# A change to a kernel

A Trainium2 kernel in raw Bass. Each change is traced through the code before it is run; then its result is given, and at the end why.

## The inputs

From the reference program:

~~~python
D_MODEL = 1024
BATCH = 1
SEQ = 512
DEPTH = 2
N_A = DEPTH // 2
N_B = DEPTH - N_A
N_HEADS = 16
HEAD_DIM = D_MODEL // N_HEADS
CONV_W = 31
FFN_DIM = 2816
FFN_CONV_W = 3
PLE_DIM = 256
Q_BLOCK = 128
LN_EPS = 1e-5
DN_ALPHA = (2.0 * DEPTH) ** 0.25
DN_BETA = (8.0 * DEPTH) ** -0.25
D_MIX = D_MODEL
GLA_HEADS = 4
GLA_DK = 64
GLA_DV = 128
GLA_WIDTH = GLA_HEADS * GLA_DV
GLA_KEY_WIDTH = GLA_HEADS * GLA_DK
GLA_GATE_RANK = 16
GLA_GATE_TEMP = 16.0
GLA_CHUNK = 64
MLA_HEADS = 4
MLA_NOPE = 128
MLA_ROPE = 64
MLA_QK = MLA_NOPE + MLA_ROPE
MLA_DV = 128
MLA_WIDTH = MLA_HEADS * MLA_DV
MLA_Q_RANK = 256
MLA_KV_RANK = 128
ROPE_THETA = 10000.0
EPS = 1e-6
IN_SPLITS = (GLA_KEY_WIDTH, GLA_KEY_WIDTH, GLA_WIDTH, GLA_GATE_RANK, GLA_WIDTH,
             MLA_Q_RANK, MLA_KV_RANK, MLA_ROPE, MLA_WIDTH)
D_IN = sum(IN_SPLITS)
_drawn_inputs = setup_inputs
def setup_inputs(seed=0):
    out = dict(first_inputs(seed))
    for name, value in second_inputs(seed + 1).items():
        if name != "x":
            out[name + "_2"] = value
    return out
def setup_inputs(seed=0):
    import zlib
    import numpy as np
    out = dict(_drawn_inputs(seed))
    spreads = {}
    factors = {'a_pw1_b': 4.223,
     'a_dw_b': 3.973,
     'a_ln_g': 7.214,
     'a_ln_b': 8.0,
     'ffn_conv_b': 6.864,
     'b_gla_gate_2': 8.0,
     'gla_norm_g_2': 4.676,
     'mla_q_norm_g_2': 8.0,
     'mla_kv_norm_g_2': 8.0,
     'q_head_g_2': 8.0,
     'k_head_g_2': 8.0}
    for name, (base, spread) in spreads.items():
        noise = np.random.default_rng([zlib.crc32(name.encode()), seed]).standard_normal(out[name].shape)
        drawn = base * np.exp(spread * noise) if base else spread * noise
        out[name] = __import__('jax').numpy.asarray(drawn.astype(out[name].dtype))
    for name, factor in factors.items():
        out[name] = (out[name] * factor).astype(out[name].dtype)
    return out
~~~

## The kernel

This version passes the check below. Parts that the changes do not touch are left out, as marked.

~~~python
from contextlib import ExitStack
import concourse.bass as bass
from concourse import mybir
ALU = mybir.AluOpType
ACT = mybir.ActivationFunctionType
AX = mybir.AxisListType
F32 = mybir.dt.float32
FR = mybir.dt.float32r
BF = mybir.dt.bfloat16
I32 = mybir.dt.int32
S = 512
D = 1024
KD = 8
FT = 22
NU = 8
# ... lines 16 to 21 left out
LNEXP = 6
def grouped(mat, nk, cols, g):
    out = []
    for c0 in range(0, len(cols), g):
        out += [(mat, k, c) for k in range(nk) for c in cols[c0:c0 + g]]
    return out
# ... lines 28 to 32 left out
def weight_order():
    o = []
    def align():
        while len(o) % 4:
            o.append(None)
    for f in range(8):
        o.extend([("pw1", k, f) for k in range(KD)] + [("pw1", k, 8 + f) for k in range(KD)])
    o += grouped("pw2", KD, list(range(8)), 4)
    for layer in range(2):
        if layer == 1:
            o += grouped("wq", KD, list(range(8)), 4)
            o += grouped("wk", KD, list(range(8)), 4)
            align()
            for half in range(2):
                o += [("wv", k, 4 * half + c) for k in range(KD) for c in range(4)]
            o += grouped("wo", KD, list(range(8)), 1)
        for f0 in range(0, 8, 4):
            o += grouped(f"pg{layer}", KD, list(range(f0, f0 + 4)), 4)
            o += grouped(f"pp{layer}", 2, list(range(f0, f0 + 4)), 1)
        o += ffn_order(layer)
        o += grouped(f"down{layer}", FT, list(range(8)), 1)
# ... lines 54 to 68 stand in the diff
def param_order():
    o = [("b1", 16), ("dww", 8 * TAPS), ("dwb", 8), ("lng", 8), ("lnb", 8), ("b2", 8)]
    for i in range(2):
        o += [(f"mixg{i}", 8), (f"mixb{i}", 8), (f"fcw{i}", 3 * FT), (f"fcb{i}", FT),
              (f"fg{i}", 8), (f"fb{i}", 8), (f"ng{i}", 8), (f"bgg{i}", 2), (f"glag{i}", 1),
              (f"mqg{i}", 2), (f"mkvg{i}", 1), (f"qgn{i}", 1), (f"qga{i}", 1), (f"qgb{i}", 1),
              (f"kgn{i}", 1), (f"kga{i}", 1), (f"kgb{i}", 1)]
    at, n = {}, 0
    for name, w in o:
        at[name] = n
# ... lines 79 to 87 stand in the diff
        self.count = {}
    def put(self, eng, fn, *deps, inc=True, sem=None, by=1):
        sem = sem or eng
        tok = None
        if inc:
            self.count[sem] = self.count.get(sem, 0) + by
            tok = (sem, self.count[sem])
        self.items[eng].append((fn, flat(deps), sem if inc else None, by))
        return tok
    def last(self):
        return [(e, self.count[e]) for e in ("pe", "act", "dve", "pool") if e in self.count]
    def emit(self, eng, e, sems):
        seen = {}
        for fn, deps, sem, by in self.items[eng]:
            for s, v in deps:
                if seen.get(s, 0) < v:
# ... lines 104 to 122 left out
    def __init__(self, t, free=()):
        self.t = t
        self.free = list(free)
def build(nc, a, out):
# ... lines 127 to 131 left out
    def sb(stack, name, shape, dt=F32):
        return stack.enter_context(nc.sbuf_tensor(name, shape, dt))
    with ctx:
        bank = [Buf(ctx.enter_context(nc.psum_tensor(f"bank{i}", [128, 512], F32))) for i in range(8)]
# ... lines 136 to 142 left out
        X = sb(ctx, "X", [128, KD, S])
        XH = sb(ctx, "XH", [128, KD, S], FR)
        XL = sb(ctx, "XL", [128, KD, S], FR)
# ... lines 146 to 148 left out
        st = sb(ctx, "st", [128, 64])
        def C(name, rows=slice(0, 128)):
            o, n = CONST[name]
            return cst[rows, o:o + n]
        def P(name, j=0, rows=slice(0, 128)):
            return prm[rows, par[name] + j:par[name] + j + 1]
        def act(o, i, f, *deps, bias=None, scale=None, accum=None):
            kw = {}
            if bias is not None:
                kw["bias"] = bias
            if scale is not None:
                kw["scale"] = scale
            if accum is not None:
                kw["accum_out"] = accum
            return q.put("act", lambda e: e.activation(o, i, f, **kw), *deps)
        def stt(o, i0, s, i1, op0, op1, *deps):
            return q.put("dve", lambda e: e.scalar_tensor_tensor(out=o, in0=i0, scalar=s, in1=i1,
                                                                  op0=op0, op1=op1), *deps)
        def tt(o, i0, i1, op, *deps, eng="dve"):
            return q.put(eng, lambda e: e.tensor_tensor(o, i0, i1, op), *deps)
        def ts(o, i0, s1, s2, op0, op1, *deps, eng="dve"):
            if op1 is None:
                return q.put(eng, lambda e: e.tensor_scalar(o, i0, s1, None, op0), *deps)
            return q.put(eng, lambda e: e.tensor_scalar(o, i0, s1, s2, op0, op1), *deps)
        def cp(o, i, *deps, eng="dve"):
            return q.put(eng, lambda e: e.tensor_copy(o, i), *deps)
        def table(n):
            q.put("act", lambda e: e.add_instruction(mybir.InstLoadActFuncSet(
                name=nc.get_next_instruction_name(), engine=mybir.EngineType.Activation, act_func_set_id=n)), inc=False)
        def mm(o, l, r, start, stop, *deps, inc=False):
            return q.put("pe", lambda e: e.matmul(o, l, r, start=start, stop=stop, skip_group_check=True),
                         *deps, inc=inc)
        def dma(sem, o, i, *deps, eng="sp"):
            return q.put(eng, lambda e: e.dma_start(o, i), *deps, sem=sem, by=16)
        def split(h, l, x, *deps, hi="act"):
            if hi == "act":
                t = act(h, x, ACT.Copy, *deps)
            else:
                t = cp(h, x, *deps)
            return tt(l, x, h.bitcast(F32), ALU.subtract, t, *deps)
# ... lines 189 to 210 left out
        def take(what, n=1):
            while order[state["pos"]] is None:
                skip()
            p = state["pos"]
            assert order[p] == what, (order[p], what)
            u, j = p // NU, p % NU
            assert j + n <= NU
            if j == 0 or u >= state["made"]:
                ensure(u)
            state["pos"] += n
            s = u % SLOTS
            ends = state["pos"] % NU == 0
            return (wh[s].t[:, j * 128:(j + n) * 128], wl[s][:, j * 128:(j + n) * 128], ready[u], ends, wh[s])
        def skip():
# ... lines 225 to 228 left out
            if state["pos"] % NU == 0:
                wh[(p // NU) % SLOTS].free = [("pe", q.count["pe"])]
        chains = []
        def step():
            if chains:
                c = chains.pop(0)
                try:
                    next(c)
                    chains.append(c)
                except StopIteration:
                    pass
# ... lines 240 to 254 stand in the diff
                        slot.free = [t]
                    if last:
                        toks.append(t)
                if (k + 1) * len(cols) % 4 == 0:
                    step()
            return toks
        nb = [0]
        def banks(n, pool=6):
# ... lines 263 to 273 stand in the diff
            for k in range(nk):
                h, l, wd, ends, slot = take((mat, k, c0), 4)
                xh, xl, dep = lhs(k)
                for i, b in enumerate(bb):
                    ts_ = slice(i * 128, (i + 1) * 128)
                    last = k == nk - 1
                    mm(b.t[:, :], xh[:, ts_], h, k == 0, False, wd, dep, b.free if k == 0 else None)
                    mm(b.t[:, :], xl[:, ts_], h, False, False)
                    t = mm(b.t[:, :], xh[:, ts_], l, False, last, inc=last or (ends and i == 3))
                    if last:
                        toks.append(t)
                if ends:
                    slot.free = [t]
                step()
            return toks
        class Ring:
# ... lines 290 to 292 left out
            def get(self):
                self.n += 1
                return self.b[(self.n - 1) % len(self.b)]
        tmp = Ring(ctx, "tmp", 4, [128, S])
        sqr = Ring(ctx, "sqr", 2, [128, S])
# ... lines 298 to 301 left out
        class Stats:
# ... lines 303 to 305 left out
            def add(self, x, dep):
# ... lines 307 to 319 left out
            def rows(self):
# ... lines 321 to 326 left out
            def done(self, n, eps):
# ... lines 328 to 337 left out
                tr = q.put("pool", lambda e: e.tensor_tensor(r, v, C("mhalf")[:, 0:4], ALU.pow), t1, t_c)
# ... lines 339 to 345 left out
                if self.c:
                    t3 = stt(nm, m, -1.0, r, ALU.mult, ALU.mult, tr)
                    db = tmp.get()
                    t4 = tt(db.t[:, :].rearrange("p (j n) -> p j n", j=4), idb,
# ... lines 350 to 367 left out
        xa = lambda f: X[:, f, :]
        xh = lambda f: XH[:, f, :]
        xl = lambda f: XL[:, f, :]
        ph = ExitStack()
# ... lines 372 to 393 left out
        def make_diags(f):
            got = []
# ... lines 396 to 486 left out
        def ffn(layer, xt, over):
# ... lines 488 to 499 left out
            for f0 in range(0, 8, 4):
                cols = list(range(f0, f0 + 4))
# ... lines 502 to 539 left out
            def evac(c, b, t):
# ... lines 541 to 550 left out
        ph = ExitStack()
        Q = sb(ph, "Q", [128, KD, S])
        K = sb(ph, "K", [128, KD, S])
        pair = {n: Ring(ph, n, 2, [128, S], FR, over) for n in ("qh", "ql", "kh", "kl")}
# ... lines 555 to 557 left out
        def evac_qk(dst, scale, toks):
            def evac(c, b, t):
# ... lines 560 to 565 left out
        for half in range(2):
            bb = banks(4)
# ... lines 568 to 609 left out
        def sb_soft(h, bs, zt):
            m, sh, sl = mr.get(), shr.get(), slr.get()
            tm = []
# ... lines 613 to 646 left out
        def sb_out(h, am, te):
            hp, r = h // 2, slice(64 * (h % 2), 64 * (h % 2) + 64)
            ob = bank[6 + hp % 2]
# ... lines 650 to 665 left out
        to = []
# ... lines 667 to 681 left out
        to = to[1::2]
# ... lines 683 to 694 left out
        ph = ExitStack()
# ... lines 696 to 698 left out
        def rope_tables():
            ang, rr, kk = sqr.get(), acc_s, acc_q
            posi = rr.t[:, :].bitcast(I32)
            t = dma("d_pos", posi, a["pos"].partition_broadcast(128), rr.free)
            yield
            yield
            t = cp(ang.t[:, :], posi, t, ang.free)
            t = ts(ang.t[:, :], ang.t[:, :], C("invf"), None, ALU.mult, None, t)
            magic = 12582912.0
            p1, p2, p3 = 6.28125, 0.0019340515136718750, 1.2556659146679e-06
            for dst, quarter, shift in ((sinT, 0.0, 0.0), (cosT, 0.25, 1.5707963267948966)):
                t1 = ts(kk.t[:, :], ang.t[:, :], 0.15915494309189535, quarter, ALU.mult, ALU.add, t, kk.free)
                t1 = ts(kk.t[:, :], kk.t[:, :], magic, None, ALU.add, None, t1)
                yield
                t1 = ts(kk.t[:, :], kk.t[:, :], -magic, None, ALU.add, None, t1)
                t1 = stt(rr.t[:, :], kk.t[:, :], -p1, ang.t[:, :], ALU.mult, ALU.add, t1)
                yield
                t1 = stt(rr.t[:, :], kk.t[:, :], -p2, rr.t[:, :], ALU.mult, ALU.add, t1)
                t1 = stt(rr.t[:, :], kk.t[:, :], -p3, rr.t[:, :], ALU.mult, ALU.add, t1)
                yield
                if shift:
                    t1 = ts(rr.t[:, :], rr.t[:, :], shift, None, ALU.add, None, t1)
                t1 = ts(rr.t[:, :], rr.t[:, :], 3.1415925, -3.1415925, ALU.min, ALU.max, t1)
                t = t2 = act(dst[:, :], rr.t[:, :], ACT.Sin, t1, over)
                kk.free = [t1]
                yield
            rr.free = [t2]
            t1 = ts(sinT[:, :], sinT[:, :], C("sgn"), None, ALU.mult, None, t2)
            ang.free = [t1]
            t_rope.append(t1)
        R128 = slice(0, 128)
        wgu = sb(ph, "wgu", [128, 256])
        gq = sb(ph, "gq", [128, 2, S])
        gk = sb(ph, "gk", [128, 2, S])
        gv = sb(ph, "gv", [128, 4, S])
        gates = sb(ph, "gates", [128, 8, S])
        lab = sb(ph, "lab", [128, 2, S])
        eb = sb(ph, "eb", [128, 2, S])
        PT = sb(ph, "PT", [128, 4, S])
        ket = PT[:, 0:2, :].rearrange("p a (b n) -> p (a b) n", b=2)
        atm = [PT[:, 2 + i, :] for i in range(2)]
        stt_ = sb(ph, "states", [128, 2, 8, 128])
        cq = sb(ph, "cq", [128, 2, S])
        ckv = sb(ph, "ckv", [128, S])
        kpa = sb(ph, "kpa", [128, S])
        kpb = sb(ph, "kpb", [128, S])
        cqh, cql, ckh, ckl = XH[:, 4:6, :], XL[:, 4:6, :], XH[:, 6, :], XL[:, 6, :]
        qr, kr = eb, kpb
# ... lines 747 to 779 stand in the diff
            s = Stats(centred=False)
            for f in range(KD):
                s.add(xa(f), xt[f])
            tprev = ("pe", q.count["pe"])
            s.done(D, 1e-6)
            ht = []
            for f in range(KD):
                u = tmp.get()
                t = stt(u.t[:, :], xa(f), P("ng" + L, f), bank[6].t[:, :], ALU.mult, ALU.mult, s.ta, u.free)
                t1 = split(xh(f), xl(f), u.t[:, :], t, tprev, xt[f])
                u.free = [t1]
                ht.append(t1)
            bank[6].free = [t]
            rh = lambda k: (xh(k), xl(k), ht[k])
            fl = over if layer == 0 else q.last()
            atf = [[q.put("dve", lambda e, i=i: e.memset(atm[i], 0.0), fl)] for i in range(2)]
            lrb = tmp.get()
            lr = lrb.t
            got = {}
            def to_sbuf(dst):
                def evac(c, b, t):
                    t = act(dst(c), b[:, :], ACT.Copy, t, fl)
                    got[c] = t
                    return t
                return evac
            def evac0(c, b, t):
                if c == 0:
                    act(kpa[0:64, :], b[0:64, :], ACT.Copy, t, fl)
                    t1 = act(kpa[64:128, :], b[0:64, :], ACT.Copy, t, fl)
                    t2 = cp(lr[64:80, :], b[64:80, :], t, t1, lrb.free)
                    for r0, r1 in ((0, 32), (32, 0), (64, 32), (96, 0)):
                        t2 = cp(kpb[r0:r0 + 32, :], b[r1:r1 + 32, :], t, t1, fl)
                    got[c] = [t1, t2]
# ... lines 813 to 828 stand in the diff
                t = mm(b.t[:, :], wgu[64:80, i * 128:(i + 1) * 128], lr[64:80, :], True, True, got[0], t_wgu,
                       b.free, inc=True)
                lrb.free = [t]
                u, v = tmp.get(), tmp.get()
                t = ts(u.t[:, :], b.t[:, :], P("bgg" + L, i), None, ALU.add, None, t, u.free)
                b.free = [t]
                t = stt(v.t[:, :], u.t[:, :], -1.0, u.t[:, :], ALU.mult, ALU.min, t, v.free)
                t = act(v.t[:, :], v.t[:, :], ACT.Exp, t)
                t = act(v.t[:, :], v.t[:, :], ACT.Ln, t, bias=1.0)
                t = stt(u.t[:, :], u.t[:, :], 0.0, v.t[:, :], ALU.min, ALU.subtract, t)
                v.free = [t]
                t = q.put("dve", lambda e, i=i, u=u: e.tensor_tensor_scan(
                    lab[:, i, :], C("scan"), u.t[:, :], 0.0, ALU.mult, ALU.add), t, fl)
                u.free = [t]
                tb[i] = t
                teb[i] = act(eb[:, i, :], lab[:, i, :], ACT.Exp, t, fl, scale=0.0625)
                yield
            def low_rank():
# ... lines 847 to 864 stand in the diff
            chains.append(forget(1))
            chains.append(low_rank())
            bb = banks(4)
            tgv = []
            for i, t in enumerate(token_major("in" + L, KD, 8, bb, rh)):
                t = act(gv[:, i, :], bb[i].t[:, :], ACT.Copy, t, fl)
                bb[i].free = [t]
                tgv.append(t)
# ... lines 873 to 880 stand in the diff
                u, v = tmp.get(), tmp.get()
                t = act(u.t[:, :], lab[:, i, :], ACT.Exp, tb[i], u.free, scale=-0.0625)
                lc = lab[:, i, :].rearrange("p (c n) -> p c n", c=8)
                bl = lc[:, :, 63:64].broadcast_to([128, 8, 64])
                t2 = tt(v.t[:, :].rearrange("p (c n) -> p c n", c=8), bl, lc, ALU.subtract, tb[i], v.free)
                t2 = act(v.t[:, :], v.t[:, :], ACT.Exp, t2, scale=0.0625)
                t2 = tt(v.t[:, :], v.t[:, :], gk[:, i, :], ALU.mult, t2, got[6 + i])
# ... lines 888 to 908 stand in the diff
                           b.free if p == 0 else None, inc=p == 3)
                ta_ = []
                for p in range(4):
# ... lines 912 to 923 stand in the diff
                       b.free if p == 0 else None)
                for n in range(8):
                    c = slice(n * 64, n * 64 + 64)
                    t = mm(b.t[:, c], stt_[r, i, n, :], gq[r, i, c], False, n == 7, tst[i], inc=n == 7)
# ... lines 928 to 948 stand in the diff
                    t = mm(b.t[:, c:c + 256], ket[r, m // 2, i * 128:(i + 1) * 128],
                           gv[r, m // 2, i * 256:(i + 1) * 256], True, True, tke[i], tgv, b.free, inc=True)
# ... lines 951 to 990 stand in the diff
            def evac_q(c, b, t):
                dst = qraw[c] if c < 4 else (lab[:, c - 4, :] if c < 6 else rb[:, c - 6, :])
# ... lines 993 to 1004 stand in the diff
            def evac_k(c, b, t):
                t = act(kraw[c], b[:, :], ACT.Copy, t, tla)
                got[("k", c)] = t
                return t
            rk = lambda k: (ckh, ckl, tck)
            linear("ukv" + L, 1, list(range(4)), 4, rk, evac_k)
            def rope(dst, xa_, xb_, ga, gb, deps, free):
                u, v = tmp.get(), tmp.get()
                t1 = stt(u.t[:, :], xa_, ga, cosT[:, :], ALU.mult, ALU.mult, deps, u.free, t_rope)
                t2 = stt(v.t[:, :], xb_, gb, sinT[:, :], ALU.mult, ALU.mult, deps, v.free)
                t3 = tt(dst, u.t[:, :], v.t[:, :], ALU.add, t1, t2, free)
                u.free = [t3]
                v.free = [t3]
                return t3
            tkr = rope(kr[:, :], kpa[:, :], kpb[:, :], P("kga" + L), P("kgb" + L), got[0], fl)
            tqr = [rope(qr[:, i, :], lab[:, i, :], rb[:, i, :], P("qga" + L), P("qgb" + L),
                        [got[("q", 4 + i)], got[("q", 6 + i)]], tla) for i in range(2)]
# ... lines 1022 to 1051 stand in the diff
                t = act(gv[:, i, :], bb[i].t[:, :], ACT.Copy, t, tla)
# ... lines 1053 to 1059 stand in the diff
            def att_scores(j):
# ... lines 1061 to 1067 stand in the diff
                c = 3 * j
                nm, sumr, rc = (sm[:, c + i_:c + i_ + 1] for i_ in range(3))
                t = q.put("dve", lambda e: e.reduce_max(nm, b.t[:, 0:n], AX.X, negate=True), t, fl)
                p = tmp.get()
                t = act(p.t[:, 0:n], b.t[:, 0:n], ACT.Exp, t, p.free, bias=nm, accum=sumr)
                b.free = [t]
                t = q.put("dve", lambda e: e.reciprocal(rc, sumr), t)
                pp[j] = (p, ts(p.t[:, 0:n], p.t[:, 0:n], rc, None, ALU.mult, None, t))
            def att_turn(j):
# ... lines 1077 to 1083 stand in the diff
                p.free = [t1]
                t = act(PT[:, 0:qb + 1, qs], b.t[:, 0:n].rearrange("p (k n) -> p k n", n=128), ACT.Copy, t1, ptf)
                b.free = [t]
                tpt[h].append(t)
            def att_out(h):
                b = bank[6 + h % 2]
                for kb in range(4):
                    t = mm(b.t[:, kb * 128:S], gv[:, kb, h * 128:(h + 1) * 128], PT[:, kb, kb * 128:S], kb == 0, kb == 3,
                           tpt[h], tmv, b.free if kb == 0 else None, inc=kb == 3)
                u = tmp.get()
                tu = tt(u.t[:, :], b.t[:, :], gates[:, 4 + h, :], ALU.mult, t, got[16 + h], u.free)
                b.free = [tu]
                mt[4 + h] = split(xh(4 + h), xl(4 + h), u.t[:, :], tu, ("pe", q.count["pe"]))
                u.free = [mt[4 + h]]
                return [t]
            for j in range(16 + 3):
                if j < 16:
                    att_scores(j)
                if j >= 6 and j % 4 == 2:
# ... lines 1103 to 1116 stand in the diff
        sems = {n: ctx.enter_context(nc.semaphore("s_" + n)) for n in names}
        block = ctx.enter_context(nc.Block())
        @block.sync
        def _(e):
            q.emit("sp", e, sems)
            e.wait_ge(sems["d_o"], q.count["d_o"])
        @block.tensor
        def _(e):
            q.emit("pe", e, sems)
        @block.scalar
        def _(e):
            q.emit("act", e, sems)
        @block.vector
        def _(e):
            q.emit("dve", e, sems)
        @block.gpsimd
        def _(e):
            q.emit("pool", e, sems)
def lay_out(x):
# ... lines 1136 to 1161 left out
    at, npar = param_order()
    pr = np.zeros((128, npar), np.float32)
    def put(name, v):
        v = v.reshape(-1, 128).T
        pr[:, at[name]:at[name] + v.shape[1]] = v
# ... lines 1167 to 1191 left out
    return {"wstream": ws, "params": pr, "xt": turn(f["x"][0], KD),
            "pt": np.stack([turn(f["p"][i, 0], 2) for i in range(2)]),
            "pos": np.ascontiguousarray(f["positions_2"]), "wgu": np.ascontiguousarray(f["w_gla_gate_up_2"])}
def constants():
    import numpy as np
    c = np.zeros((128, NCONST), np.float32)
    def put(name, v):
        o, n = CONST[name]
        c[:, o:o + n] = v
    i, j = np.meshgrid(np.arange(128), np.arange(128), indexing="ij")
    put("ident", i == j)
    put("ones", 1.0)
    put("tri", np.where(i >= j, -1.0, 0.0))
    put("msb", np.where(i >= j, NEG, 0.0))
    put("mml", np.where(j > i, NEG, 0.0))
    put("mgl", (i <= j) & (i // 64 == j // 64))
    put("scan", np.arange(512)[None, :] % 64 != 0)
    p = np.arange(128)[:, None]
    put("invf", np.float32(10000.0) ** (-(2.0 * (p % 32)).astype(np.float32) / np.float32(64)))
    put("sgn", np.where(p % 64 < 32, -1.0, 1.0))
    put("mhalf", -0.5)
    put("one", 1.0)
    put("epsr", 1e-6)
    return c
def kernel(**inputs):
    import numpy as _np
    import concourse.bacc as _bacc
    from concourse import mybir as _mybir
    from concourse.bass_utils import run_bass_kernel_spmd as _run
# ... lines 1221 to 1232 left out
~~~

## The check

Each version is built for the chip and then run in the instruction-level simulator with its race detector on. The run must end, and the outputs must be finite and agree with the reference within bounds. A version can fail by a data race, a semaphore race, a deadlock, NaN or inf, wrong values, a read of memory that it has not written, or a refusal by the build. The simulator fills memory that was never written with NaN and refuses most reads of bytes that still belong to an earlier tile. The race detector takes semaphore waits and drains, with what follows from them, as order. Queue order serves between TensorE's matmuls and transposes, except in the row-tile case below; on another engine it does not order a compute instruction's write after an earlier compute instruction's read, whatever the distance. It also counts as data races, when nothing orders them, two engines on one PSUM bank and 32-partition quadrant, reads included; two matmuls from different row tiles of one tiling mode into one bank and quadrant; and two Pool instructions in which different Q7 cores both read or both write the same 16 partitions, the cores being counted from each operand's start partition. A wait on an engine's compute instruction covers its earlier compute instructions. Most reads of SBUF or PSUM bytes last written under another tensor's name are refused, padding included.

## Change 1, to the kernel above

~~~diff
--- before.py
+++ after.py
@@ -54,15 +54,16 @@
     for layer in range(2):
         align()
         o += grouped(f"in{layer}", KD, list(range(4)), 4)
-        o += grouped(f"in{layer}", KD, list(range(12, 20)), 4)
-        align()
         o += [(f"in{layer}", k, 8 + c) for k in range(KD) for c in range(4)]
         o += grouped(f"in{layer}", KD, list(range(4, 8)), 4)
+        o += grouped(f"in{layer}", KD, list(range(12, 20)), 2)
         o += grouped(f"uq{layer}", 2, [4, 5, 6, 7, 0, 1, 2, 3], 4)
         o += grouped(f"ukv{layer}", 1, list(range(4)), 4)
         align()
         o += [(f"ukv{layer}", 0, 4 + c) for c in range(4)]
-        o += grouped(f"out{layer}", KD, list(range(8)), 4)
+        for c in range(8):
+            o += [(f"out{layer}", k, c) for k in range(4)]
+        o += [(f"out{layer}", k, c) for c0 in (0, 4) for k in range(4, KD) for c in range(c0, c0 + 4)]
     while len(o) % NU:
         o.append(None)
     return o
@@ -79,9 +80,9 @@
         n += w
     return at, n
 CONST = {"ident": (0, 128), "ones": (128, 128), "tri": (256, 128), "msb": (384, 128), "mml": (512, 128),
-         "mgl": (640, 128), "scan": (768, 512), "invf": (1280, 1), "sgn": (1281, 1), "mhalf": (1282, 8),
-         "one": (1290, 1), "epsr": (1291, 1)}
-NCONST = 1292
+         "mgl": (640, 128), "scan": (768, 512), "invf": (1280, 1), "sgn": (1281, 1), "mhalf": (1282, 16),
+         "one": (1298, 1), "epsr": (1299, 1)}
+NCONST = 1300
 class Queue:
     def __init__(self):
         self.items = {e: [] for e in ("pe", "act", "dve", "pool", "sp")}
@@ -240,15 +241,15 @@
         def drain():
             while chains:
                 step()
-        def group(mat, nk, cols, banks, rhs, n=S):
+        def group(mat, nk, cols, banks, rhs, n=S, k0=0):
             toks = []
-            for k in range(nk):
+            for k in range(k0, nk):
                 xh, xl, dep = rhs(k)
                 for c, b in zip(cols, banks):
                     h, l, wd, ends, slot = take((mat, k, c))
                     o = b.t[:, 0:n]
                     last = k == nk - 1
-                    mm(o, h, xh, k == 0, False, wd, dep, b.free if k == 0 else None)
+                    mm(o, h, xh, k == k0, False, wd, dep, b.free if k == k0 else None)
                     mm(o, h, xl, False, False)
                     t = mm(o, l, xh, False, last, inc=last or ends)
                     if ends:
@@ -263,11 +264,11 @@
             got = [bank[(nb[0] + i) % pool] for i in range(n)]
             nb[0] += n
             return got
-        def linear(mat, nk, cols, g, rhs, evac, pool=6):
+        def linear(mat, nk, cols, g, rhs, evac, pool=6, k0=0):
             for c0 in range(0, len(cols), g):
                 cc = cols[c0:c0 + g]
                 bb = banks(len(cc), pool)
-                for c, b, t in zip(cc, bb, group(mat, nk, cc, bb, rhs)):
+                for c, b, t in zip(cc, bb, group(mat, nk, cc, bb, rhs, k0=k0)):
                     b.free = [evac(c, b.t, t)]
         def token_major(mat, nk, c0, bb, lhs):
             toks = []
@@ -747,33 +748,45 @@
         rn, rb_ = [0], [0]
         krh = sb(ph, "krh", [128, 2, S])
         sm = sb(ph, "sm", [128, 64])
-        def rms_rows(norms, n, scales=(1.0, 1.0)):
+        vr = sb(ph, "vr", [128, 128])
+        def pair_take():
+            rb_[0] += 1
+            return bank[6 + rb_[0] % 2]
+        def pair_give(b, t):
+            b.free = [t]
+        def rms(norms, n, get, give, scale=1.0, diag="dve"):
             m = len(norms)
-            w = bank[6 + rb_[0] % 2]
+            w = get()
             for i, parts in enumerate(norms):
                 for k, (x, rows, dep) in enumerate(parts):
                     for j in range(4):
                         first = i + k + j == 0
                         tm = mm(w.t[:, 4 * i + j:4 * i + j + 1], x[:, j * 128:(j + 1) * 128], C("ones", rows)[:, 0:1],
                                 first, False, dep, t_c, w.free if first else None, inc=j == 3)
-            c = 16 * (rn[0] % 2)
-            v, r = st[:, 16 + c:16 + c + 4 * m], st[:, 24 + c:24 + c + 4 * m]
+            c = 32 * (rn[0] % 4)
+            v, r = vr[:, c:c + 4 * m], vr[:, c + 16:c + 16 + 4 * m]
             rn[0] += 1
-            t = ts(v, w.t[:, 0:4 * m], 1.0 / n, 1e-6, ALU.mult, ALU.add, tm)
-            w.free = [t]
+            yield
+            c = scale ** -2
+            t = ts(v, w.t[:, 0:4 * m], c / n, c * 1e-6, ALU.mult, ALU.add, tm)
+            give(w, t)
             tr = q.put("pool", lambda e: e.tensor_tensor(r, v, C("mhalf")[:, 0:4 * m], ALU.pow), t, t_c)
-            out = []
-            for i in range(m):
+            yield
+            def spread(i):
                 d = tmp.get()
-                t = stt(d.t[:, :].rearrange("p (j n) -> p j n", j=4), C("ident").unsqueeze(1).broadcast_to([128, 4, 128]),
-                        scales[i], r[:, 4 * i:4 * i + 4].unsqueeze(2).broadcast_to([128, 4, 128]), ALU.mult, ALU.mult,
-                        tr, d.free)
-                b = bank[6 + rb_[0] % 2]
-                rb_[0] += 1
+                ri = r[:, 4 * i:4 * i + 4]
+                if diag == "act":
+                    for j in range(4):
+                        t = act(d.t[:, j * 128:(j + 1) * 128], C("ident"), ACT.Copy, tr, d.free if j == 0 else None,
+                                scale=ri[:, j:j + 1])
+                else:
+                    t = tt(d.t[:, :].rearrange("p (j n) -> p j n", j=4), C("ident").unsqueeze(1).broadcast_to([128, 4, 128]),
+                           ri.unsqueeze(2).broadcast_to([128, 4, 128]), ALU.mult, tr, d.free)
+                b = get()
                 t = mm(b.t[:, :], C("ones"), d.t[:, :], True, True, t, b.free, inc=True)
                 d.free = [t]
-                out.append((b, t))
-            return out, tm
+                return b, t
+            return tm, spread
         for layer in range(2):
             L = str(layer)
             t_wgu = dma(f"d_g{layer}", wgu[64:80, :], a["wgu"][layer], over if layer == 0 else q.last())
@@ -813,16 +826,15 @@
                     return t2
                 dst = ckv[:, :] if c == 1 else cq[:, c - 2, :]
                 return to_sbuf(lambda c: dst)(c, b, t)
+            if layer == 0:
+                chains.append(rope_tables())
             linear("in" + L, KD, [0, 1, 2, 3], 4, rh, evac0)
+            drain()
+            table(LNEXP)
             def evac_gate(c, b, t):
                 t = act(gates[:, c - 12, :], b[:, :], ACT.Silu, t, fl)
                 got[c] = t
                 return t
-            if layer == 0:
-                chains.append(rope_tables())
-            linear("in" + L, KD, list(range(12, 20)), 4, rh, evac_gate)
-            drain()
-            table(LNEXP)
             tb, teb, tcn = [None, None], [None, None], {}
             def forget(i):
                 b = bank[6 + i]
@@ -847,18 +859,18 @@
                 sq = [sqr.get(), sqr.get()]
                 ps = [act(sq[k].t[:, :], cq[:, k, :], ACT.Square, got[2 + k], sq[k].free) for k in range(2)]
                 yield
-                ((rs, t),), tm = rms_rows([[(sq[k].t[:, :], R128, ps[k]) for k in range(2)]], 256)
+                tm, spread = yield from rms([[(sq[k].t[:, :], R128, ps[k]) for k in range(2)]], 256, pair_take, pair_give)
                 sq[0].free = sq[1].free = [tm]
-                yield
+                rs, t = spread(0)
                 for k in range(2):
                     t1 = tcn[k] = stt(cq[:, k, :], cq[:, k, :], P("mqg" + L, k), rs.t[:, :], ALU.mult, ALU.mult, t)
                 rs.free = [t1]
                 sq = sqr.get()
                 t = act(sq.t[:, :], ckv[:, :], ACT.Square, got[1], sq.free)
                 yield
-                ((rs, t),), tm = rms_rows([[(sq.t[:, :], R128, t)]], 128)
+                tm, spread = yield from rms([[(sq.t[:, :], R128, t)]], 128, pair_take, pair_give)
                 sq.free = [tm]
-                yield
+                rs, t = spread(0)
                 tcn[2] = stt(ckv[:, :], ckv[:, :], P("mkvg" + L), rs.t[:, :], ALU.mult, ALU.mult, t)
                 rs.free = [tcn[2]]
             chains.append(forget(0))
@@ -873,8 +885,13 @@
             linear("in" + L, KD, [4, 5, 6, 7], 4, rh,
                    to_sbuf(lambda c: gq[:, c - 4, :] if c < 6 else gk[:, c - 6, :]))
             drain()
-            tx_free = ("pe", q.count["pe"])
             mt = {}
+            gfree = [bank[i] for i in range(4, 8)]
+            def gtake():
+                return gfree.pop(0)
+            def give(b, t):
+                b.free = [t]
+                gfree.append(b)
             tqd, tki, tke, vb = [None] * 2, [None] * 2, [None] * 2, [None] * 2
             for i in range(2):
                 tqd[i] = stt(gq[:, i, :], gq[:, i, :], 0.125, eb[:, i, :], ALU.mult, ALU.mult, got[4 + i], teb[i])
@@ -888,21 +905,21 @@
                 tki[i] = tt(gk[:, i, :], gk[:, i, :], u.t[:, :], ALU.mult, t, t2)
                 u.free = [tki[i]]
                 vb[i] = (v, t2)
-            ob, oa = {}, {}
+            ob, oa, to = {}, {}, {}
             def gla_turn(i):
                 v, t2 = vb[i]
-                b, = banks(1)
+                b = gtake()
                 for j in range(4):
                     o, x = b.t[:, j * 128:(j + 1) * 128], v.t[:, j * 128:(j + 1) * 128]
                     t3 = q.put("pe", lambda e, o=o, x=x: e.transpose(o, x, C("ident")), t2, b.free, inc=j == 3)
                 v.free = [t3]
                 t4 = cp(ket[:, :, i * 128:(i + 1) * 128], b.t[:, :].rearrange("p (j n) -> p j n", j=4), t3, fl)
-                b.free = [t4]
+                give(b, t4)
                 tke[i] = t4
             def gla_scores(h):
                 i, r = h // 2, slice(64 * (h % 2), 64 * (h % 2) + 64)
                 at = atm[h % 2]
-                b, = banks(1)
+                b = gtake()
                 for p in range(4):
                     c = slice(p * 128, (p + 1) * 128)
                     t = mm(b.t[:, c], gk[r, i, c], gq[r, i, c], True, True, tki[i], tqd[i],
@@ -912,12 +929,12 @@
                     c = slice(p * 128, (p + 1) * 128)
                     ta_.append(q.put("dve", lambda e, at=at, b=b, c=c: e.copy_predicated(
                         at[:, c], C("mgl").bitcast(I32), b.t[:, c]), t, atf[h % 2]))
-                b.free = [ta_[-1]]
+                give(b, ta_[-1])
                 oa[h] = ta_
             def gla_out(h):
                 i, r = h // 2, slice(64 * (h % 2), 64 * (h % 2) + 64)
                 at = atm[h % 2]
-                b, = banks(1)
+                b = gtake()
                 for p in range(4):
                     c = slice(p * 128, (p + 1) * 128)
                     mm(b.t[:, c], gv[:, p, h * 128:(h + 1) * 128], at[:, c], p == 0, False, oa[h], tgv,
@@ -928,21 +945,22 @@
                 atf[h % 2] = [t]
                 sq = sqr.get()
                 ob[h] = (b, sq, act(sq.t[:, :], b.t[:, :], ACT.Square, t, sq.free))
-            def gla_norm(h):
-                b, sq, t = ob[h]
-                ((rs, t1),), tm = rms_rows([[(sq.t[:, :], R128, t)]], 128)
-                sq.free = [tm]
-                u = tmp.get()
-                t = stt(u.t[:, :], b.t[:, :], P("glag" + L), gates[:, h, :], ALU.mult, ALU.mult, t, u.free, got[12 + h])
-                b.free = [t]
-                t = tt(u.t[:, :], u.t[:, :], rs.t[:, :], ALU.mult, t, t1)
-                rs.free = [t]
-                mt[h] = split(xh(h), xl(h), u.t[:, :], t, tx_free)
-                u.free = [mt[h]]
+            def gla_norms(hs):
+                tm, spread = yield from rms([[(ob[h][1].t[:, :], R128, ob[h][2])] for h in hs], 128, gtake, give)
+                for i, h in enumerate(hs):
+                    b, sq, t = ob[h]
+                    sq.free = [tm]
+                    rs, t1 = spread(i)
+                    gt = gates[:, h, :]
+                    t = stt(gt, b.t[:, :], P("glag" + L), gt, ALU.mult, ALU.mult, t, got[12 + h])
+                    give(b, t)
+                    to[h] = tt(gt, gt, rs.t[:, :], ALU.mult, t, t1)
+                    give(rs, to[h])
+                    yield
             tst = [[None] * 8 for _ in range(2)]
             ub = {}
             def gla_updates(i, n0):
-                pair = banks(2)
+                pair = [gtake(), gtake()]
                 for m in range(n0, min(n0 + 4, 7)):
                     r = slice(64 * (m % 2), 64 * (m % 2) + 64)
                     b, c = pair[m % 2], (m % 4) // 2 * 256
@@ -951,40 +969,59 @@
                     ub[i, m] = (b, b.t[:, c:c + 256])
                 for m in range(n0, min(n0 + 4, 7)):
                     ub[i, m] += (t,)
-            def gla_states(n0):
+            def gla_states(i, n0):
                 for n in range(n0, min(n0 + 4, 7)):
-                    for i in range(2):
-                        b, o, t = ub[i, n]
-                        for hh in range(2):
-                            rr_ = slice(64 * hh, 64 * hh + 64)
-                            t2 = stt(stt_[rr_, i, n + 1, :], stt_[rr_, i, n, :], eb[rr_, i, 64 * n + 63:64 * n + 64],
-                                     o[rr_, 128 * hh:128 * hh + 128], ALU.mult, ALU.add, t, tst[i][n], teb[i], fl)
-                            if hh == 0:
-                                t1 = t2
-                        b.free = [t2]
-                        tst[i][n + 1] = [t1, t2]
+                    b, o, t = ub[i, n]
+                    for hh in range(2):
+                        rr_ = slice(64 * hh, 64 * hh + 64)
+                        t2 = stt(stt_[rr_, i, n + 1, :], stt_[rr_, i, n, :], eb[rr_, i, 64 * n + 63:64 * n + 64],
+                                 o[rr_, 128 * hh:128 * hh + 128], ALU.mult, ALU.add, t, tst[i][n], teb[i], fl)
+                        if hh == 0:
+                            t1 = t2
+                    tst[i][n + 1] = [t1, t2]
+                    if n + 2 >= min(n0 + 4, 7):
+                        give(b, t2)
             for i in range(2):
                 tst[i][0] = q.put("pool", lambda e, i=i: e.memset(stt_[:, i, 0, :], 0.0), fl)
-            gla_turn(0)
-            gla_turn(1)
-            gla_scores(0)
-            gla_updates(0, 0)
-            gla_updates(1, 0)
-            gla_scores(1)
-            gla_states(0)
-            gla_updates(0, 4)
-            gla_updates(1, 4)
-            gla_states(4)
+            def gla():
+                gla_turn(0)
+                yield
+                gla_turn(1)
+                yield
+                gla_updates(0, 0)
+                gla_scores(0)
+                yield
+                gla_states(0, 0)
+                gla_updates(0, 4)
+                gla_scores(1)
+                yield
+                gla_states(0, 4)
+                gla_updates(1, 0)
+                yield
+                gla_out(0)
+                gla_states(1, 0)
+                gla_updates(1, 4)
+                yield
+                gla_states(1, 4)
+                gla_out(1)
+                gla_scores(2)
+                yield
+                yield from gla_norms([0, 1])
+                gla_scores(3)
+                yield
+                gla_out(2)
+                yield
+                gla_out(3)
+                yield
+                yield from gla_norms([2, 3])
+            chains.append(gla())
+            linear("in" + L, KD, list(range(12, 20)), 2, rh, evac_gate, pool=4)
+            tx_free = ("pe", q.count["pe"])
             tcq = [split(cqh[:, k, :], cql[:, k, :], cq[:, k, :], tcn[k], tx_free) for k in range(2)]
             tck = split(ckh, ckl, ckv[:, :], tcn[2], tx_free)
-            gla_out(0)
-            gla_scores(2)
-            gla_out(1)
-            gla_norm(0)
-            gla_scores(3)
-            gla_out(2)
-            gla_norm(1)
-            gla_out(3)
+            drain()
+            for h in range(4):
+                mt[h] = split(xh(h), xl(h), gates[:, h, :], to[h], tx_free)
             tla = [("pe", q.count["pe"]), ("dve", q.count["dve"]), ("act", q.count["act"])]
             qraw = [gq[:, 0, :], gq[:, 1, :], gk[:, 0, :], gk[:, 1, :]]
             rb = eb
@@ -993,12 +1030,6 @@
                 t = act(dst, b[:, :], ACT.Copy, t, tla)
                 got[("q", c)] = t
                 return t
-            def last_norms():
-                gla_norm(2)
-                yield
-                gla_norm(3)
-                yield
-            chains.append(last_norms())
             linear("uq" + L, 2, [4, 5, 6, 7, 0, 1, 2, 3], 4, lambda k: (cqh[:, k, :], cql[:, k, :], tcq[k]), evac_q)
             kraw = [stt_[:, 0, 0:4, :], stt_[:, 0, 4:8, :], stt_[:, 1, 0:4, :], stt_[:, 1, 4:8, :]]
             kraw = [x.rearrange("p c n -> p (c n)") for x in kraw]
@@ -1022,30 +1053,53 @@
             tsk = tt(kpa[:, :], kpa[:, :], kpa[:, :], ALU.mult, tkr)
             tsq = [tt(lab[:, i, :], lab[:, i, :], lab[:, i, :], ALU.mult, tqr[i]) for i in range(2)]
             tqk = [[] for _ in range(4)]
-            def norm_squares(h):
-                got_ = []
-                for key, raw in ((False, qraw[h]), (True, kraw[h])):
-                    sq = sqr.get()
-                    got_.append((sq, tt(sq.t[:, :], raw, raw, ALU.mult, got[("k" if key else "q", h)], sq.free)))
-                return h, got_
-            def norm_head(h, sqs):
-                r = slice(64 * (h % 2), 64 * (h % 2) + 64)
-                sides = [(lab[r, h // 2, :], r, tsq[h // 2]), (kpa[r, :], r, tsk)]
-                outs, tm = rms_rows([[(sq.t[:, :], R128, t), side] for (sq, t), side in zip(sqs, sides)], 192,
-                                    (192 ** -0.5, 1.0))
-                for sq, _ in sqs:
+            def halves():
+                for c in range(8):
+                    b = bank[4 + c % 2]
+                    for k in range(4):
+                        h, l, wd, ends, slot = take(("out" + L, k, c))
+                        mm(b.t[:, :], h, xh(k), k == 0, False, wd, mt[k], b.free if k == 0 else None)
+                        mm(b.t[:, :], h, xl(k), False, False)
+                        t = mm(b.t[:, :], l, xh(k), False, k == 3, inc=k == 3 or ends)
+                        if ends:
+                            slot.free = [t]
+                        if k == 3:
+                            t = tt(xa(c), xa(c), b.t[:, :], ALU.add, t)
+                            b.free = [t]
+                            xn[c] = t
+                        if k % 2 == 1:
+                            yield
+            xn = [None] * KD
+            sides = {False: [(lab[64 * (h % 2):64 * (h % 2) + 64, h // 2, :], slice(64 * (h % 2), 64 * (h % 2) + 64),
+                              tsq[h // 2]) for h in range(4)],
+                     True: [(kpa[64 * (h % 2):64 * (h % 2) + 64, :], slice(64 * (h % 2), 64 * (h % 2) + 64),
+                             tsk) for h in range(4)]}
+            def head_norms(key):
+                parts = []
+                for h in range(4):
+                    sq = sqr.get() if h < 2 else tmp.get()
+                    raw, t = (kraw if key else qraw)[h], got[("k" if key else "q", h)]
+                    if h % 2:
+                        t = tt(sq.t[:, :], raw, raw, ALU.mult, t, sq.free)
+                    else:
+                        t = act(sq.t[:, :], raw, ACT.Square, t, sq.free)
+                    parts.append((sq, t))
+                tm, spread = yield from rms([[(sq.t[:, :], R128, t), side] for (sq, t), side in zip(parts, sides[key])],
+                                            192, pair_take, pair_give, 1.0 if key else 192 ** -0.5, "act")
+                for sq, _ in parts:
                     sq.free = [tm]
-                (bq, t), (bk, tk_) = outs
-                t1 = stt(qraw[h], qraw[h], P("qgn" + L), bq.t[:, :], ALU.mult, ALU.mult, t)
-                t2 = tt(qr[r, h // 2, :], qr[r, h // 2, :], bq.t[r, :], ALU.mult, t, tqr[h // 2])
-                bq.free = [t2]
-                t3 = stt(kraw[h], kraw[h], P("kgn" + L), bk.t[:, :], ALU.mult, ALU.mult, tk_)
-                t4 = tt(krh[r, h // 2, :], kr[r, :], bk.t[r, :], ALU.mult, tk_, tkr, fl)
-                bk.free = [t4]
-                tqk[h] += [t1, t2, t3, t4]
-            def norms():
                 for h in range(4):
-                    norm_head(*norm_squares(h))
+                    r = slice(64 * (h % 2), 64 * (h % 2) + 64)
+                    b, t = spread(h)
+                    if key:
+                        t1 = stt(kraw[h], kraw[h], P("kgn" + L), b.t[:, :], ALU.mult, ALU.mult, t)
+                        t2 = tt(krh[r, h // 2, :], kr[r, :], b.t[r, :], ALU.mult, t, tkr, fl)
+                    else:
+                        t1 = stt(qraw[h], qraw[h], P("qgn" + L), b.t[:, :], ALU.mult, ALU.mult, t)
+                        t2 = tt(qr[r, h // 2, :], qr[r, h // 2, :], b.t[r, :], ALU.mult, t, tqr[h // 2])
+                    b.free = [t2]
+                    tqk[h] += [t1, t2]
+                    yield
             bb = banks(4)
             tmv = []
             for i, t in enumerate(token_major("ukv" + L, 1, 4, bb, rk)):
@@ -1053,7 +1107,10 @@
                 bb[i].free = [t]
                 tmv.append(t)
             drain()
-            norms()
+            chains.append(halves())
+            for key in (False, True):
+                for _ in head_norms(key):
+                    step()
             ptf = tla
             items = [(h, qb) for h in range(4) for qb in range(4)]
             pp, tpt = {}, [[] for _ in range(4)]
@@ -1061,7 +1118,7 @@
                 h, qb = items[j]
                 r = slice(64 * (h % 2), 64 * (h % 2) + 64)
                 n, qs = 128 * (qb + 1), slice(qb * 128, qb * 128 + 128)
-                b, = banks(1)
+                b, = banks(1, 4)
                 mm(b.t[:, 0:n], qraw[h][:, qs], kraw[h][:, 0:n], True, False, tqk[h], b.free)
                 mm(b.t[:, 0:n], qr[r, h // 2, qs], krh[r, h // 2, 0:n], False, False)
                 t = mm(b.t[:, qs], identb[:, :], mml[:, :], False, True, t_cb, inc=True)
@@ -1077,7 +1134,7 @@
                 h, qb = items[j]
                 n, qs = 128 * (qb + 1), slice(qb * 128, qb * 128 + 128)
                 p, t = pp[j]
-                b, = banks(1)
+                b, = banks(1, 4)
                 for kb in range(qb + 1):
                     o, x = b.t[:, kb * 128:(kb + 1) * 128], p.t[:, kb * 128:(kb + 1) * 128]
                     t1 = q.put("pe", lambda e, o=o, x=x: e.transpose(o, x, C("ident")), t, b.free, inc=kb == qb)
@@ -1103,14 +1160,15 @@
                     ptf = att_out((j - 6) // 4)
                 if 2 <= j < 18:
                     att_turn(j - 2)
-            xn = [None] * KD
+                step()
+            drain()
             def evac_out(c, b, t):
-                t = tt(xa(c), xa(c), b[:, :], ALU.add, t)
+                t = tt(xa(c), xa(c), b[:, :], ALU.add, t, xn[c])
                 xn[c] = t
                 if layer == 1:
                     dma("d_o", a["o"][:, c * S:(c + 1) * S], xa(c), t)
                 return t
-            linear("out" + L, KD, list(range(8)), 4, lambda k: (xh(k), xl(k), mt[k]), evac_out)
+            linear("out" + L, KD, list(range(8)), 4, lambda k: (xh(k), xl(k), mt[k]), evac_out, k0=4)
             xt = xn
         ph.close()
         names = sorted({s for s in q.count})
~~~

### Trace

1. Hunks in order.
 - `weight_order`: gates (12..19) move after 4..7 in pairs. `out` becomes per-column k 0..3, then k 4..7 in fours.
 - `CONST`: `mhalf` 8→16 wide, `NCONST` 1300.
 - `group`/`linear`: start index `k0`.
 - `rms_rows` becomes generator `rms`, with scratch `vr` [128,128] and banks from callbacks.
 - `rope_tables` runs under the first linear. `table(LNEXP)` now precedes the gates.
 - `low_rank` uses `rms`.
 - GLA takes banks from `gfree` (4..7) and becomes a chain under the gate linear, which uses banks 0..3. Norm results go in place into `gates`.
 - `last_norms` is removed.
 - `halves` computes half of `out` in banks 4/5. `head_norms` batches four heads.
 - Attention uses banks 0..3; the final linear uses `k0=4`.

2. Weight order against takes. After `align()`, `in` 0..3 is 32 entries, `token_major` takes 8 times 4, then 4..7 is 32 entries, all on multiples of 4, so `j + n <= NU` holds. The gate linear takes k over pairs, matching `grouped(..., 2)`. `halves` takes c=0 k=0..3 up to c=7. The last linear takes k=4..7 for columns 0..3, then 4..7. No other `take` runs between `chains.append(halves())` and the `drain()` after attention. Matches.

3. `k0`: the first matmul has `start` at k==k0 and waits on `b.free` there, so the k=4 group starts cleanly. `evac_out` adds onto `xa(c)` after `xn[c]`. `mt[4..7]` are set in `att_out`. Arithmetic is whole.

4. Rope earlier: it uses one `sqr` buffer, `acc_s` and `acc_q` with their free lists, and `evac0` touches none of them. `drain()` finishes it before `low_rank` takes two `sqr` buffers. Closed.

5. Activation tables: does Silu after `table(LNEXP)` read a wrong set? The Trainium skill (ScalarE page) says a compiler back-end pass puts a load before each activation that needs one. The former code also interleaved Sin and Silu with no printed `table` between them. Cost only.

6. Can `low_rank` hold bank 6/7 across a yield while `forget` writes it? Steps go forget(0), forget(1), low_rank (squares), then both forgets end, and only then does low_rank enter `rms`. By then it is alone. Closed by round-robin order.

7. `gfree` by hand.
 - Turns leave [6,7,4,5]. updates(0,0) holds 6,7; scores(0) uses 4, leaving [5,4]. states(0,0) gives 6,7.
 - updates(0,4) holds 5,4; scores(1) uses 6. states(0,4) gives 4 at n=5 and 5 at n=6, leaving [7,6,4,5].
 - updates(1,0) holds 7,6; out(0) holds 4; states(1,0) leaves [5,7,6]. updates(1,4) holds 5,7; states(1,4) leaves [6,7,5].
 - out(1) holds 6; scores(2) uses 7, leaving [5,7]. The norm row bank is 5, then given; spread takes 7, gives 4 and 7; the second spread takes 5, gives 6 and 5.
 - out(2) and out(3) then leave two banks for the last norms.
 Never empty, and every `give` carries the last reader. Update banks are given at the last two n, after both their columns were read.

8. `got[12+h]`: is it set when read? A pair steps at k=1,3,5,7. Gates 12 and 13 are evacuated after step 4, 14 and 15 after step 8. The first spread is at step 10, and the second norm call is later. No missing key. Gate reads wait on `got[12 + h]`; in-place products are ordered by `t` and `t1`.

9. Rings: `vb` holds two `tmp` buffers, and no `tmp.get()` occurs before both turns free them. `sqr`: out(0) and out(1) take both, and the first `gla_norms` frees them before out(2). `atm[0]`: scores(2) waits on `atf[0]` from out(0); scores(3) waits on out(1).

10. `vr`: slots start at 0,32,64,96; v is 16 wide, r 16 wide, ending at 128. Six calls per layer wrap around. A reuse of v comes after DVE waited, directly or through PE and ACT, on the old Pool power. A reuse of r by Pool waits on a newer DVE token, which follows the old readers. `c = scale ** -2` comes after the slices were formed. With scale 192^-0.5, v = ss + 192e-6, whose power -0.5 is the scaled norm. `mhalf` 16 covers 4m=16.

11. Act diag: Copy with a `[128,1]` fp32 scale is a per-partition pointer operand, allowed by the ScalarE page. Four writes fill 512 columns, and PE waits on the last. `d.free` is waited on at j=0, and ACT is FIFO for the rest.

12. `tx_free` now follows the last gate matmul, which increments, so XH/XL 0..7 are no longer read. `mt[h]` splits wait on `to[h]` and `tx_free`. `tla` is taken after the drain, so reuse of gq, gk, gv, lab, eb and PT is covered.

13. `head_norms` matmuls into one bank w. For h=0: four 128-row matmuls on `sq`, then four on rows 0:64 of `lab`. For h=1: four 128-row matmuls, then four on rows 64:128. Formerly one call held one head, so one 64-row tile only. Now both row tiles of the 64-row mode write one bank and all quadrants with no semaphore wait between them. Is that a conflict? Between them always stand four full-array matmuls (`C("ones", rows)` with R128). Queue order serves between a full-height matmul and a half-height one, since they are not two tiles of one mode, and the full one occupies both row halves. Rows 0:64 → full → rows 64:128 is therefore ordered by transitivity. The TensorE page also states that matmuls start and complete in program order, yet the PSUM page warns about row tiles. A detector that judges the pair alone, without the chain, would call this a race. This stays the open risk.

14. The same place for values: `first` is true once, each column's first write overwrites, and the side accumulates. Columns 4i+j are distinct. Correct.

15. `head_norms` buffers: h=2,3 squares take two `tmp`; spread takes the others first, then these after `sq.free = [tm]`. In-place `qraw[h]` writes follow the ACT square through the PE wait on later ACT work. Row bank and spread banks alternate 6/7, each with its free list set before reuse.

16. `halves`: bank 4/5 is awaited at k=0 and freed by its DVE add. Attention uses banks 0..3 and `att_out` 6/7. XH 0..3 are not rewritten meanwhile; `att_out` writes 4..7 after the current PE count. Any leftover of `halves` would be drained before the final linear reuses 4 and 5.

17. Space: `vr` adds 512 bytes and constants 32 bytes per partition; the total cannot be formed, and growth is small.

18. Weighing: bank bookkeeping, rings, weight order and tokens all close. The riskiest access is the pair of row tiles in `head_norms`' row bank, closed by the full-height `sq` matmuls queued between them. The forecast is a pass, with a PSUM race as the alternative.

Verdict before the run: it passes the check (chance of passing: 66 in 100).

### Result

The version failed with a data race.

~~~text
PsumBankConflict: PSUM bank conflict (core 0): PE WRITE(bank7) and the earlier PE WRITE(bank7) both use PSUM bank 7, partitions 0-31, and nothing orders them: the earlier instruction is PE instruction #6585 and engine PE is only synchronized with PE instructions through #6577. PSUM collision: two Tensor Engine matmuls from different row tiles (stationary operands at SBUF partitions 0 and 64, tiling mode 64x128) write the same PSUM bank quadrant (partitions 0-127 and 0-127) without ordering. The PE array runs different row tiles of one tiling mode concurrently; on trn2 this is NRT error 1004 (PSUM_COLLISION) at 4 or more fp32 columns per matmul and silently wrong sums at 1-2 columns.
Prior Instruction I-7945 :  PE Matmult out=[dt.float32@bank7_set+3:[[512, 128], [1, 1]]] in=[dt.float32@cst_set+128:[[1300, 64], [1, 1]], dt.float32@lab_set+384:[[1024, 64], [1, 128]]] start_tensor_calc=False stop_tensor_calc=False tile_size=(64, 128) tile_position=(0, 0)  update:S[s_pe]++1
Current Instruction I-7951 :  PE Matmult out=[dt.float32@bank7_set+4:[[512, 128], [1, 1]]] in=[dt.float32@cst_set+83328:[[1300, 64], [1, 1]], dt.float32@lab_set+65536:[[1024, 64], [1, 128]]] start_tensor_calc=False stop_tensor_calc=False tile_size=(64, 128) tile_position=(64, 0) 
~~~

## Trying a fix

Step 13 left this open: lab_set row tiles 0 (#6585, bank7+3) and 64 (bank7+4) meet in `w`, and intervening full-height matmuls give no order to this check. PE must wait for its own increments between parts; one `tm` dependency in `rms` covers every tile change, for `kpa` too.

~~~diff
--- before.py
+++ after.py
@@ -763,5 +763,5 @@
                         first = i + k + j == 0
                         tm = mm(w.t[:, 4 * i + j:4 * i + j + 1], x[:, j * 128:(j + 1) * 128], C("ones", rows)[:, 0:1],
-                                first, False, dep, t_c, w.free if first else None, inc=j == 3)
+                                first, False, dep, t_c, w.free if first else tm, inc=j == 3)
             c = 32 * (rn[0] % 4)
             v, r = vr[:, c:c + 4 * m], vr[:, c + 16:c + 16 + 4 * m]
~~~

At j == 0 of each later part, `tm` is the previous part's incremented token; at other j it is None. The half-height side therefore waits past the preceding head's side, whichever row tile that used. The token always precedes the waiting matmul, so no cycle arises. The risk is that the left-out part of `emit` treats a PE wait on `s_pe` specially, or that this race hid a second fault; a pass is more likely. Chance of passing: 79 in 100.

The patched version passed the check.

The run confirms that waits on the PE's own increments remove this conflict; it was not run on a chip. The patch cures the fault but over-orders: each `head_norms` call gains seven waits where three at head changes would do, and the two-part `low_rank` and `gla_norms` calls gain one between full-height parts, giving up queue-only issue there. "PE must wait for its own increments" is too strong: separate banks per row tile would also serve.

## Why change 1 failed

The rule that decides is in the stated check: queue order serves between TensorE's matmuls and transposes, "except in the row-tile case below", so two row tiles of one mode that write one bank and quadrant need a wait or an explicit drain between them.

Before the change both sides of a `norm_head` call shared one `r`, and a later head's first matmul waited on `w.free`, a DVE read behind the earlier writes.

The message names the chip's error for row tiles that run at the same time. These simulator runs do not show whether the full-height matmuls in between would keep the two tiles apart on a chip.

The trace in hindsight. Step 13 found the exact site: "Rows 0:64 → full → rows 64:128 is therefore ordered by transitivity." It took a full-height matmul for a fence, and the check text names no such fence. The TensorE page's program-order sentence was used to support this, although the PSUM page asks software to synchronise row tiles. Step 18 then counted those `sq` matmuls as the closing line.

The printed loop of the failing version shows the lack of a wait. `w.free` is awaited only when `first` is true, and the i=1 matmuls, `sq` and side alike, depend only on their own `dep` and `t_c`, neither of which follows the h=0 side matmuls. The patched version puts `tm` where that line had None. The bank list of step 7 recounts correctly.

To carry over. When a change batches several heads' partial-height matmuls into one PSUM bank and quadrant, list each matmul's start partition and look for a semaphore wait between different row tiles of one mode. Full-height matmuls queued between them do not count as order to this check.
